# A change to a kernel

A Trainium2 kernel in Tile. Each change is traced through the code before it is run; then its result is given, and at the end why.

## The inputs

From the reference program:

~~~python
D_MODEL = 1024
BATCH = 1
SEQ = 512
DEPTH = 2
HEAD_DIM = 64
ROPE_THETA = 500000.0
Q_BLOCK = 128
NORM_EPS = 1e-6
SSD_D_INNER = D_MODEL
SSD_HEAD_DIM = 64
SSD_HEADS = SSD_D_INNER // SSD_HEAD_DIM
SSD_GROUPS = 2
SSD_STATE = 128
SSD_CONV = 4
SSD_CHUNK = 128
SSD_CONV_CH = SSD_D_INNER + 2 * SSD_GROUPS * SSD_STATE
SB_HEADS = 8
SB_WIDTH = SB_HEADS * HEAD_DIM
DSA_HEADS = 8
DSA_KV_HEADS = 2
DSA_WIDTH = DSA_HEADS * HEAD_DIM
DSA_KV_WIDTH = DSA_KV_HEADS * HEAD_DIM
IDX_HEADS = 8
IDX_DIM = 64
DSA_MAX_TOPK = 256
N_BRANCH = 3
MLP_HIDDEN = 4 * D_MODEL
IN_SPLITS = (
    SSD_D_INNER,
    SSD_CONV_CH,
    SSD_HEADS,
    SB_WIDTH, SB_WIDTH, SB_WIDTH,
    DSA_WIDTH, DSA_KV_WIDTH, DSA_KV_WIDTH,
    IDX_HEADS * IDX_DIM, IDX_DIM, IDX_HEADS,
    N_BRANCH * D_MODEL,
)
IN_WIDTH = sum(IN_SPLITS)
kernel_name = "hybrid_ssd_stickbreak_dsa_block"
_drawn_inputs = setup_inputs
def setup_inputs(seed: int = 0) -> dict:
    key = jax.random.key(seed)
    ks = jax.random.split(key, 24)
    f32 = jnp.float32
    def nrm(k, shape, scale):
        return jax.random.normal(k, shape, f32) * scale
    dt = jnp.exp(jax.random.uniform(ks[10], (DEPTH, SSD_HEADS), f32)
                 * (math.log(0.1) - math.log(0.001)) + math.log(0.001))
    return {
        "x": nrm(ks[0], (BATCH, SEQ, D_MODEL), 1.0),
        "c": nrm(ks[1], (BATCH, D_MODEL), 1.0),
        "norm1_w": 1.0 + nrm(ks[2], (DEPTH, D_MODEL), 0.05),
        "ada_w": nrm(ks[3], (DEPTH, D_MODEL, 6 * D_MODEL), 0.5 * D_MODEL ** -0.5),
        "ada_b": nrm(ks[4], (DEPTH, 6 * D_MODEL), 0.02),
        "w_in": nrm(ks[5], (DEPTH, D_MODEL, IN_WIDTH), D_MODEL ** -0.5),
        "conv_w": nrm(ks[6], (DEPTH, SSD_CONV, SSD_CONV_CH), SSD_CONV ** -0.5),
        "conv_b": nrm(ks[7], (DEPTH, SSD_CONV_CH), 0.02),
        "dt_bias": dt + jnp.log(-jnp.expm1(-dt)),
        "a_log": jnp.log(jax.random.uniform(ks[8], (DEPTH, SSD_HEADS), f32, 1.0, 16.0)),
        "d_skip": 1.0 + nrm(ks[9], (DEPTH, SSD_HEADS), 0.1),
        "ssd_norm_w": 1.0 + nrm(ks[11], (DEPTH, SSD_D_INNER), 0.05),
        "w_br_ssd": nrm(ks[12], (DEPTH, SSD_D_INNER, D_MODEL), SSD_D_INNER ** -0.5),
        "w_br_sb": nrm(ks[13], (DEPTH, SB_WIDTH, D_MODEL), SB_WIDTH ** -0.5),
        "w_br_dsa": nrm(ks[14], (DEPTH, DSA_WIDTH, D_MODEL), DSA_WIDTH ** -0.5),
        "w_out": nrm(ks[15], (DEPTH, D_MODEL, D_MODEL), D_MODEL ** -0.5),
        "norm2_w": 1.0 + nrm(ks[16], (DEPTH, D_MODEL), 0.05),
        "w_up": nrm(ks[17], (DEPTH, D_MODEL, MLP_HIDDEN), D_MODEL ** -0.5),
        "w_down": nrm(ks[18], (DEPTH, MLP_HIDDEN, D_MODEL), MLP_HIDDEN ** -0.5),
        "final_norm_w": 1.0 + nrm(ks[19], (D_MODEL,), 0.05),
    }
def setup_inputs(seed=0):
    import zlib
    import numpy as np
    out = dict(_drawn_inputs(seed))
    spreads = {}
    factors = {'conv_b': 8.0, 'd_skip': 3.793, 'ssd_norm_w': 4.854}
    for name, (base, spread) in spreads.items():
        noise = np.random.default_rng([zlib.crc32(name.encode()), seed]).standard_normal(out[name].shape)
        drawn = base * np.exp(spread * noise) if base else spread * noise
        out[name] = __import__('jax').numpy.asarray(drawn.astype(out[name].dtype))
    for name, factor in factors.items():
        out[name] = (out[name] * factor).astype(out[name].dtype)
    return out
~~~

## The kernel

This version passes the check below. Parts that the changes do not touch are left out, as marked.

~~~python
import math
from contextlib import ExitStack
import numpy as np
import concourse.bass as bass
import concourse.tile as tile
from concourse import mybir
from concourse._compat import with_exitstack
F32 = mybir.dt.float32
F32R = mybir.dt.float32r
AF = mybir.ActivationFunctionType
ALU = mybir.AluOpType
PSUM = bass.MemoryType.PSUM
DRAM = bass.MemoryType.DRAM
P = 128
T = 512
D = 1024
NK = 8
# ... lines 18 to 47 left out
M_SH1, M_SC1, M_G1, M_SH2, M_SC2, M_G2 = 0, 8, 16, 24, 32, 40
PAIR = [(0, P), (P, P)]
# ... lines 50 to 52 left out
        self.job, self.k0, self.nk, self.first, self.last = job, k0, nk, first, last
        self.left = 0
        self.H = None
# ... lines 56 to 61 left out
ALL = slice(0, T)
HALVES = [slice(0, T // 2), slice(T // 2, T)]
class Job:
    def __init__(self, name, src, nk, cols, ms, rhs, evac, need=(), kbase=0, dve=1.3, pre=None, halves=False,
                 each=False, step=4):
        self.name, self.src, self.nk, self.cols, self.ms = name, src, nk, cols, ms
        self.rhs, self.evac, self.need, self.pre = rhs, evac, need, pre
        self.kbase, self.dve, self.halves, self.each, self.step = kbase, dve, halves, each, step
        self.ps = self.fin = None
        self.bank = None
        self.open = self.left = 0
    def pieces(self):
        return [Piece(self, k0, min(self.step, self.nk - k0), k0 == 0, k0 + self.step >= self.nk)
                for k0 in range(0, self.nk, self.step)]
    def units(self, fin):
        self.fin = fin
        ps = self.pieces()
        cs = HALVES if self.halves else [ALL]
        self.left = len(cs)
        return [Unit(p, c) for c in cs for p in ps]
def paired(fin, a, b):
    a.fin = b.fin = fin
    a.left = b.left = 2
    ps = a.pieces() + b.pieces()
# ... lines 86 to 89 left out
    def __init__(self, name, nk, form, lhs, tiles, evac, by_parts=False, need=(), pre=None):
        super().__init__(name, None, nk, [], range(tiles), None, evac, need=need, dve=0.65, pre=pre, step=2)
        self.form, self.lhs, self.by_parts = form, lhs, by_parts
        self.ps = None
    def units(self, fin):
        self.fin = fin
        ps = self.pieces()
# ... lines 97 to 105 left out
class Stream:
    def __init__(self, fin, name, gen, need=(), weight=1.0, slack=0.0):
        self.fin, self.name, self.gen, self.need, self.weight, self.slack = fin, name, gen, tuple(need), weight, slack
        self.used = self.at = 0.0
        self.val = None
    def ready(self):
        return all(n in self.fin for n in self.need)
# ... lines 113 to 123 left out
def tile_trunk(ctx: ExitStack, tc: tile.TileContext, io, out, depth=DEPTH):
# ... lines 125 to 127 left out
    xp = ctx.enter_context(tc.tile_pool(name="xp", bufs=8))
    ap_ = ctx.enter_context(tc.tile_pool(name="ap", bufs=8))
    wp = ctx.enter_context(tc.tile_pool(name="wp", bufs=2))
    pa = ctx.enter_context(tc.tile_pool(name="pa", bufs=28))
    tf = ctx.enter_context(tc.tile_pool(name="tf", bufs=15))
    sm = ctx.enter_context(tc.tile_pool(name="sm", bufs=8))
    yp = ctx.enter_context(tc.tile_pool(name="yp", bufs=2))
    ad = ctx.enter_context(tc.tile_pool(name="ad", bufs=2))
    psp = ctx.enter_context(tc.tile_pool(name="psp", bufs=1, space=PSUM))
    drp = ctx.enter_context(tc.tile_pool(name="drp", bufs=2, space=DRAM))
    def tmp():
        return tf.tile([P, T], F32, name="tmp", tag="tmp")
    def hl():
        return (pa.tile([P, T], F32R, name="paH", tag="pa"), pa.tile([P, T], F32R, name="paL", tag="pa"))
# ... lines 142 to 145 left out
    def qk_bank():
        return psp.tile([P, T], F32, name="qk", tag="qk", bufs=2)
    def tr_bank():
        return psp.tile([P, T], F32, name="tr", tag="tr", bufs=2)
# ... lines 150 to 153 left out
    def split(src, H, L):
        act.copy(H, src)
        dve.tensor_sub(L, src, H)
    def full():
        return pa.tile([P, T], F32, name="paF", tag="pa")
    def mm3(ps, a, b, start, stop):
        pe.matmul(ps, a[0], b[0], start=start, stop=False)
        pe.matmul(ps, a[0], b[1], start=False, stop=False)
        pe.matmul(ps, a[1], b[0], start=False, stop=stop)
# ... lines 163 to 188 left out
    ones, ident, causal = (fixed(P) for i in range(3))
# ... lines 190 to 215 left out
    for i, nm, src in ((0, "ada_b", io["ada_b"].rearrange("l (r c) -> (l r) c", c=P)),
                       (0, "norm1_w", io["norm1_w"].rearrange("l (r c) -> (l r) c", c=P)),
                       (0, "norm2_w", io["norm2_w"].rearrange("l (r c) -> (l r) c", c=P)),
                       (1, "ssd_norm_w", io["ssd_norm_w"].rearrange("l (r c) -> (l r) c", c=P)),
                       (1, "conv_b", io["conv_b"].rearrange("l (r c) -> (l r) c", c=P)),
                       (2, "conv_w", io["conv_w"].rearrange("l j (r c) -> (l j r) c", c=P))):
# ... lines 222 to 232 left out
    def vec(nm, l=0, per=None):
# ... lines 234 to 236 left out
    mod = [fixed(48) for l in range(depth)]
    def ada_sum(l, u, a):
        ps = tr_bank()
# ... lines 240 to 248 left out
        ps = qk_bank()[:, 0:W]
# ... lines 250 to 266 left out
    def ada(l, name, units, pool_, tag, pace):
        wv = io["ada_w"][l].rearrange("(k p) c -> p k c", p=P)
        late = None
        for u in units:
            a = pool_.tile([P, T], F32, name="aacc", tag=tag or "aacc", bufs=None if tag else 1)
            for k in range(NK):
                raw = pool_.tile([P, T], F32, name="araw", tag=tag or "araw")
                sync.dma_start(raw, wv[:, k, u * T:(u + 1) * T])
                if k == 0:
                    act.activation(a, raw, AF.Identity, scale=cs[:, 0:1])
                else:
                    dve.scalar_tensor_tensor(a, raw, cs[:, k:k + 1], a, op0=ALU.mult, op1=ALU.add)
                t = yield 0, 0.66
                if pace:
                    yield after(clock["pe"] + pace)
                if k == 2 and late is not None:
                    yield after(late[2])
                    ada_sum(l, *late[:2])
                    yield 0.5, 0.8
                    yield done(f"{name}.{late[0]}")
                    late = None
            late = (u, a, t)
        if late is not None:
            yield after(late[2])
            ada_sum(l, *late[:2])
            yield 0.5, 0.8
            yield done(f"{name}.{late[0]}")
    def rstd_cols(s_, r_, q_):
        dve.tensor_scalar(s_, s_, 1.0 / D, EPS, op0=ALU.mult, op1=ALU.add)
        act.activation(r_, s_, AF.Ln)
        act.activation(r_, r_, AF.Exp, scale=-0.5)
        dve.tensor_mul(q_, r_, r_)
        dve.tensor_mul(q_, q_, s_)
        dve.tensor_scalar(q_, q_, -0.5, 1.5, op0=ALU.mult, op1=ALU.add)
        dve.tensor_mul(r_, r_, q_)
    xin = [None] * 4
    xt = [xp.tile([P, T], F32, name="x", tag="x") for _ in range(NK)]
    x2 = io["x"].rearrange("o t d -> (o t) d")
    xs4, xr4, xq4 = fixed(4), fixed(4), fixed(4)
    for tb in range(NTB):
        xin[tb] = wp.tile([P, 1024], F32, name="xin", tag="wH" if tb % 2 else "wL")
        sync.dma_start(xin[tb], x2[tb * P:(tb + 1) * P, :])
        q = tf.tile([P, 2, T], F32, name="xsq", tag="xsq", bufs=2)
        act.activation(q.rearrange("p a b -> p (a b)"), xin[tb], AF.Square, accum_out=xs4[:, tb:tb + 1])
    load_vectors()
    for k in range(NK):
        ps = qk_bank()
        for tb in range(NTB):
            pe.transpose(ps[:, tb * P:(tb + 1) * P], xin[tb][:, k * P:(k + 1) * P], ident)
        if k % 2:
            act.copy(xt[k], ps)
        else:
            dve.tensor_copy(xt[k], ps)
    class SumSq:
        def __init__(self):
            self.acc = None
            self.kept = {}
        def tile(self, key, c):
            if c == ALL:
                return tmp()
            if key not in self.kept:
                self.kept[key] = tmp()
            return self.kept.pop(key) if c == HALVES[1] else self.kept[key]
        def add(self, src, c=ALL, key=None):
            q = self.tile(("q", key), c)
            act.activation(q[:, c], src[:, c], AF.Square)
            if self.acc is None:
                self.acc = q
            else:
                dve.tensor_add(self.acc[:, c], self.acc[:, c], q[:, c])
    def exp_ln_set():
        tc.keep_in_program_order(act.preload_act_table_set("natural_log_exp_and_others"))
    def rstd_tile():
        return tf.tile([P, T], F32, name="rstd", tag="rstd", bufs=1)
    def rstd_of(rs, ss, scale, c=ALL):
        ps = qk_bank()[:, c]
        pe.matmul(ps, ones, ss.acc[:, c], start=True, stop=True)
        r, m, q = [ss.tile(n, c)[:, c] for n in "rmq"]
        act.activation(r, ps, AF.Ln, bias=eps, scale=scale)
        dve.tensor_scalar(m, ps, scale, EPS, op0=ALU.mult, op1=ALU.add)
        act.activation(r, r, AF.Exp, scale=-0.5)
        act.activation(q, r, AF.Square)
        dve.tensor_mul(q, q, m)
        dve.tensor_scalar(q, q, -0.5, 1.5, op0=ALU.mult, op1=ALU.add)
        dve.tensor_mul(rs[:, c], r, q)
    class Modulated:
        u = {}
        def __init__(self):
            self.H = [ap_.tile([P, T], F32R, name="aH", tag="aH") for _ in range(NK)]
            self.L = [ap_.tile([P, T], F32R, name="aL", tag="aL") for _ in range(NK)]
        def add(self, k, rs, A, sh, c=ALL):
            if c == HALVES[0]:
                self.u[k] = tmp()
            u = (tmp() if c == ALL else self.u[k])[:, c]
            dve.scalar_tensor_tensor(u, xt[k][:, c], A[:, k:k + 1], rs[:, c], op0=ALU.mult, op1=ALU.mult)
            act.activation(self.H[k][:, c], u, AF.Identity, bias=sh[:, k:k + 1])
            dve.scalar_tensor_tensor(self.L[k][:, c], u, sh[:, k:k + 1], self.H[k][:, c],
                                     op0=ALU.add, op1=ALU.subtract)
    def split_form(p):
# ... lines 366 to 372 stand in the diff
            return
        H, L = (wp.tile([P, 1024], F32R, name=n, tag=n)[:, :p.nk * T] for n in ("wH", "wL"))
        with tc.high_priority():
            split(src, H, L)
        p.H, p.L = ([X[:, k * T:(k + 1) * T] for k in range(p.nk)] for X in (H, L))
    def product(u):
        p = u.p
        j = p.job
        if j.ps is None:
            if j.pre is not None:
                j.pre()
            j.ps = {}
        for i in range(u.c.start, u.c.stop):
            if i not in j.ps:
                j.ps[i] = psp.tile([P, T], F32, name="dn", tag="dn", bufs=4)
            for k in range(p.nk):
                kk = p.k0 + k
                a = [X[:, i * P:(i + 1) * P] for X in j.lhs(kk)]
                mm3(j.ps[i], a, (p.H[k], p.L[k]), kk == 0, kk == j.nk - 1)
            if p.last:
# ... lines 393 to 395 left out
        if p.last:
            j.left -= 1
            if j.left == 0:
                j.fin.add(j.name)
    def emit_split(p):
        j = p.job
# ... lines 402 to 404 left out
        w = sum(n for _, n in j.cols)
        n = p.nk * w
        raw = wp.tile([P, 1024], F32, name="raw", tag="raw")
        rv = raw[:, :n].rearrange("p (k c) -> p k c", k=p.nk)
        o = 0
        k0 = j.kbase + p.k0
        for c0, m in j.cols:
            sync.dma_start(rv[:, :, o:o + m], j.src[:, k0:k0 + p.nk, c0:c0 + m])
            o += m
        if p.keep:
            w *= 2
            parts = [hl() for _ in range(0, n, w)]
        else:
            w = n
            parts = [(wp.tile([P, 1024], F32R, name="wH", tag="wH"), wp.tile([P, 1024], F32R, name="wL", tag="wL"))]
        p.H, p.L = [], []
        with tc.high_priority():
            for i, (H, L) in enumerate(parts):
                src = raw[:, i * w:(i + 1) * w]
                act.copy(H[:, :w], src)
                dve.tensor_sub(L[:, :w], src, H[:, :w])
                p.H += [H[:, k:k + n // p.nk] for k in range(0, w, n // p.nk)]
                p.L += [L[:, k:k + n // p.nk] for k in range(0, w, n // p.nk)]
    def emit_mm(u, ks):
        p, c = u.p, u.c
        j = p.job
# ... lines 431 to 433 left out
        if j.ps is None:
            if j.pre is not None:
                j.pre()
            j.ps = [(j.bank[i] if j.bank else acc_bank)() for i in range(len(j.ms))]
        XH, XL = j.rhs()
        for k in ks:
            kk = p.k0 + k
            for i, (o, m) in enumerate(j.ms):
                a = (p.H[k][:, o:o + m], p.L[k][:, o:o + m])
                mm3(j.ps[i][:m, c], a, (XH[kk][:, c], XL[kk][:, c]), kk == 0, kk == j.nk - 1)
        if ks[-1] < p.nk - 1:
            return
        p.left -= 1
        if p.last:
            j.left -= 1
        if p.last and (j.each or j.left == 0):
            clock["job"] = j
            with tc.high_priority():
                for i in range(len(j.ms)):
                    if j.each:
# ... lines 454 to 456 left out
            clock["job"] = None
        if p.last and j.left == 0 and j.open == 0:
            j.fin.add(j.name)
    clock = {"pe": 0.0, "dve": 0.0, "job": None}
    waiting = []
    def later(f, lat=1.8):
        j = clock["job"]
        j.open += 1
        waiting.append((max(clock["pe"], clock["dve"]) + lat, j, f))
    def run(items, ahead=2, step=2):
# ... lines 467 to 471 left out
        def look(n):
            nonlocal more
            while more and sum(isinstance(q, Unit) for q in queue) < n:
                q = next(items, None)
                if q is None:
                    more = False
                else:
                    queue.append(q)
# ... lines 480 to 483 left out
        def advance(x):
            try:
                v = x.gen.send(x.val)
            except StopIteration:
                live.remove(x)
                x.fin.add(x.name)
# ... lines 490 to 493 left out
            elif v[0] == "done":
                x.fin.add(v[1])
            elif v[0] == "at":
# ... lines 497 to 502 left out
        while True:
            look(1)
            if queue and isinstance(queue[0], Stream):
                live.append(queue.pop(0))
# ... lines 507 to 514 left out
            if due and due[0] <= clock["pe"]:
                waiting.remove(due)
                clock["job"] = due[1]
                with tc.high_priority():
                    due[2]()
                clock["job"] = None
                due[1].open -= 1
                if due[1].open == 0:
                    due[1].fin.add(due[1].name)
                continue
            u = queue[0] if queue else None
            job = u.p.job if u else None
            blocked = u is not None and job.ps is None and any(n not in job.fin for n in job.need)
            ready = [x for x in live if x.ready()]
            for x in ready:
                if x.used is None:
                    x.used = min((z.used / z.weight for z in live if z.used is not None), default=0.0) * x.weight
# ... lines 532 to 535 left out
            if u is None or blocked:
                t = [due[0]] if due else []
                t += [max(x.at, clock["dve"] - x.slack - 8.5) for x in ready]
                assert t, (job and job.name, [(x.name, x.need) for x in live])
                clock["pe"] = max(clock["pe"], min(t) + 1e-6)
                continue
            if done_k == 0:
                i = n = 0
                while len(held) < ahead:
                    look(i + 1)
                    us = [q for q in queue if isinstance(q, Unit)]
                    if i >= len(us):
                        break
                    if us[i].p.H is None:
                        emit_split(us[i].p)
                        held.append(us[i].p)
# ... lines 552 to 558 stand in the diff
            ks = list(range(done_k, min(done_k + step, u.p.nk)))
            w = (u.c.stop - u.c.start) / (len(job.ms) if isinstance(job, Rows) else T)
            on_pe(0.66 * len(ks) * len(job.ms) * w)
            done_k = ks[-1] + 1
            if done_k == u.p.nk:
                done_k = 0
                queue.pop(0)
                if u.p.last:
                    on_dve(job.dve * len(job.ms) * w)
            emit_mm(u, ks)
            if done_k == 0 and u.p in held:
                held.remove(u.p)
    o2 = out.rearrange("o t d -> (o t) d")
    late = []
    def begin(l):
        ly = {"A1": fixed(8), "A2": fixed(8),
              "h": Modulated(), "rs": rstd_tile()}
# ... lines 576 to 584 stand in the diff
        st = {}
        last = l + 1 == depth
        xd = drp.tile([P, NK, T], F32, name="xd")
        def h_of():
            return lys[l]["h"].H, lys[l]["h"].L
        cw = fixed(48)
        cb = fixed(12)
        snh = fixed(8)
        dtb = fixed(1)[:16, :]
        alog = fixed(1)[:16, :]
        dsk = fixed(1)[:16, :]
        def vectors():
# ... lines 597 to 599 left out
            nc.gpsimd.dma_start(dtb, io["dt_bias"][l].rearrange("(h o) -> h o", o=1))
            nc.gpsimd.dma_start(alog, io["a_log"][l].rearrange("(h o) -> h o", o=1))
            nc.gpsimd.dma_start(dsk, io["d_skip"][l].rearrange("(h o) -> h o", o=1))
        def rope(ps, H, L, scale=None):
            a = tmp()
            b = tmp()
# ... lines 606 to 610 left out
            if scale is None:
                act.copy(H[:r], a[:r])
# ... lines 613 to 625 left out
        def evac_misc(i, ps):
            iH, iL = hl()
            s8 = st["dt"] = tf.tile([16, T], F32, name="s8", tag="rstd", bufs=1)
            act.activation(s8, ps[96:112, :], AF.Identity, bias=dtb)
            w32 = tmp()
            act.activation(w32[0:32, :], ps[64:96, :], AF.Copy, scale=8.0 ** -0.5)
            rope(ps[0:64, :], iH, iL)
            act.copy(iH[64:128, :], iH[0:64, :])
            act.copy(iL[64:128, :], iL[0:64, :])
            st["ik"] = ((iH, iH), (iL, iL))
            def post():
                pt = tr_bank()
                for tb in range(1, 4):
                    pe.transpose(pt[:, (tb - 1) * 8:tb * 8], w32[0:8, tb * P:(tb + 1) * P], ident[:8, :8])
                dve.tensor_copy(iwT, pt[:, 0:24].rearrange("p (a b) -> p a b", a=3))
            later(post)
        def dtprep():
            dsr = fixed(8)[:16, :]
            dve.tensor_scalar(dsr, selm, dsk, None, op0=ALU.mult)
            pt = tr_bank()
            selT = tmp()[:16, :P]
            sync.dma_start(selT, io["k_sel"])
# ... lines 648 to 653 left out
            e = tmp()[:16, :]
            u = tmp()[:16, :]
            g = tmp()[:16, :]
# ... lines 657 to 668 left out
            for c in range(4):
                cs_ = slice(c * P, (c + 1) * P)
                dve.tensor_tensor_scan(out=e[:, cs_], data0=ones[:16, :], data1=u[:, cs_], initial=0.0,
# ... lines 672 to 685 left out
            dg = fixed(64)[:16, :].rearrange("p (a b) -> p a b", a=16)
# ... lines 687 to 700 left out
        def evac_iq(j):
            def f(i, ps):
                H, L = hl()
                rope(ps, H, L)
                iq[2 * j + i] = stack(H, L)
# ... lines 706 to 745 left out
        def evac_hl(key):
            def f(i, ps):
                H, L = hl()
                split(ps, H, L)
                sbt[key[i]] = (stack, twice)[i](H, L)
            return f
        def evac_v(keys):
            def f(i, ps):
                v = tmp()
                act.copy(v, ps)
                def post():
                    pt = tr_bank()
                    for tb in range(NTB):
                        pe.transpose(pt[:, tb * P:(tb + 1) * P], v[:, tb * P:(tb + 1) * P], ident)
                    vt = sbt[keys[i]] = full()
                    act.copy(vt, pt)
                later(post)
            return f
        def sbatt():
# ... lines 765 to 812 left out
            def fin(j, po):
# ... lines 814 to 849 left out
        def evac_dq(j):
            def f(i, ps):
                H, L = hl()
                rope(ps, H, L, 0.125)
                dq[2 * j + i] = stack(H, L)
            return f
        def evac_dkv(i, ps):
            if i == 0:
                H, L = hl()
# ... lines 859 to 862 left out
        def dsa():
# ... lines 864 to 895 left out
            def fin(tb, g, po):
# ... lines 897 to 940 left out
        def conv_silu(ps, ch, new=None):
# ... lines 942 to 951 left out
        def evac_bc(g):
            def f(i, ps):
                u = conv_silu(ps, 8 + 2 * i + g, full)
                sd["BC"[i], g] = u
                def post():
                    pt = tr_bank()
                    if i == 0:
                        for c in range(4):
                            pe.transpose(pt[:, c * P:(c + 1) * P], u[:, c * P:(c + 1) * P], ident)
                        bt = sd["Bt", g] = full()
                        act.copy(bt, pt)
                    else:
                        B = sd["B", g]
                        for c in range(4):
                            cs_ = slice(c * P, (c + 1) * P)
                            pe.matmul(pt[:, cs_], B[:, cs_], u[:, cs_], start=True, stop=True)
                        cbt = tf.tile([P, T], F32, name="cbt", tag="cbt", bufs=2)
                        act.copy(cbt, pt)
                        sd["CBT", g] = cbt
                later(post, 1.9)
            return f
        def evac_xs(qd):
            def f(i, ps):
                sd["xs", 2 * qd + i] = conv_silu(ps, 2 * qd + i)
# ... lines 976 to 979 left out
            def f(i, ps):
                ch = 2 * qd + i
                if ch == 0:
                    yz[0] = yp.tile([P, 4, T], F32, name="yz0", tag="yH")
                    yz[1] = yp.tile([P, 4, T], F32, name="yz1", tag="yL")
                th = tmp()
                act.activation(th, ps, AF.Tanh, scale=0.5)
                dve.scalar_tensor_tensor(yz[ch // 4][:, ch % 4, :], th, 1.0, ps, op0=ALU.add, op1=ALU.mult)
            return f
        def ssd():
# ... lines 990 to 1080 left out
            def fin(qd, q, m):
# ... lines 1082 to 1123 left out
        def gate_job(b, mp, need=()):
# ... lines 1125 to 1128 left out
                    t = tgs[b, 2 * mp + i] = tf.tile([P, T], F32, name="tg", tag="tg", bufs=2)
# ... lines 1130 to 1153 left out
        def fin_ssd():
            yield need("ssd")
            for ch in range(8):
                H, L = hl()
                src = yz[ch // 4][:, ch % 4, :]
                act.activation(H, src, AF.Identity, scale=snh[:, ch:ch + 1])
                dve.scalar_tensor_tensor(L, src, snh[:, ch:ch + 1], H, op0=ALU.mult, op1=ALU.subtract)
                yf.append((H, L))
                yield 0, 0.7
            exp_ln_set()
            st["rs"] = rstd_tile()
            rstd_of(st["rs"], sst["ss"], 0.25 / D)
            yield 0.9, 2.0
        def br_ssd(mp):
            def evac(i, ps):
                m = 2 * mp + i
                t = tmp()
                dve.scalar_tensor_tensor(t, tgs[0, m], 1.0, ps, op0=ALU.add, op1=ALU.mult)
                dve.tensor_mul(t, t, st["rs"])
                dve.tensor_add(t, t, mg[m])
                h = ap_.tile([P, T], F32R, name="aH", tag="aH")
                lo = ap_.tile([P, T], F32R, name="aL", tag="aL")
# ... lines 1176 to 1179 left out
            return Job(f"bssd{mp}", w_bs, 8, [(mp * 256, 256)], PAIR,
                       lambda: ([a[0] for a in yf], [a[1] for a in yf]), evac, need=["fin"], dve=2.5)
        ss2 = SumSq()
        h2 = Modulated.__new__(Modulated)
        h2.H, h2.L = mH, mL
        def out_pre(mp):
            if mp == 0:
                for k in range(NK):
                    xt[k] = xp.tile([P, T], F32, name="x", tag="x")
                    sync.dma_start(xt[k], xd[:, k, :])
            if mp == 3:
                exp_ln_set()
                st["rs2"] = rstd_tile()
                scale_of(l, lys[l]["A2"], M_SC2, "norm2_w")
        def norm2(c):
            rstd_of(st["rs2"], ss2, 1.0 / D, c)
            late.extend(lambda k=k: h2.add(k, st["rs2"], lys[l]["A2"], mod[l][:, M_SH2:M_SH2 + 8], c) for k in range(NK))
        def out_job(mp):
            def evac(i, ps, c=ALL):
                m = 2 * mp + i
                dve.scalar_tensor_tensor(xt[m][:, c], ps[:, c], mod[l][:, M_G1 + m:M_G1 + m + 1], xt[m][:, c],
                                         op0=ALU.mult, op1=ALU.add)
                ss2.add(xt[m], c, m)
                if m == NK - 1:
                    norm2(c)
            return Job(f"out{mp}", w_o, 8, [(mp * 256, 256)], PAIR, lambda: (mH, mL), evac,
                       pre=lambda: out_pre(mp), need=[f"ada.{7 if mp == 3 else 5}"], each=mp >= 2)
        def spill_x():
            for k in range(NK):
                sync.dma_start(xd[:, k, :], xt[k])
        def qk_job(j, need=()):
            return Job(f"qk{j}", w_in, 8, [(C_SBQ + P * j, P), (C_SBK + P * j, P)], PAIR, h_of,
                       evac_hl([("q", j), ("k", j)]), need=need, dve=0.6)
        def v_job(j, need=()):
            return Job(f"v{j}", w_in, 8, [(C_SBV + P * j, 256)], PAIR, h_of, evac_v([("v", j), ("v", j + 1)]),
                       need=need, dve=0.6)
        def dq_job(j, need=()):
            return Job(f"dq{j}", w_in, 8, [(C_DQ + P * j, 64), (C_DQ + 256 + P * j, 64),
                                           (C_DQ + P * j + 64, 64), (C_DQ + 256 + P * j + 64, 64)],
                       PAIR, h_of, evac_dq(j), need=need, dve=2.4)
        def bc_job(g, need=()):
            return Job(f"bc{g}", w_in, 8, [(C_XBC + D + g * P, P), (C_XBC + D + 256 + g * P, P)], PAIR, h_of,
                       evac_bc(g), need=need, dve=3.9)
        def xs_job(qd, need=()):
            return Job(f"xs{qd}", w_in, 8, [(C_XBC + qd * 256, 256)], PAIR, h_of, evac_xs(qd), need=need, dve=2.7)
        def z_job(qd, need=()):
            return Job(f"z{qd}", w_in, 8, [(C_Z + qd * 256, 256)], PAIR, h_of, evac_z(qd), need=need, dve=0.7)
        def iq_job(j):
            return Job(f"iq{j}", w_in, 8, [(C_IQ + 256 * j, 256)], PAIR, h_of, evac_iq(j), dve=2.4)
        def misc_job():
            return Job("misc", w_in, 8, [(C_IK, 96), (C_DT, 16)], [(0, 112)], h_of, evac_misc, dve=2.4, pre=spill_x if l else None)
        def add(jobs):
            for j in jobs:
                yield from j.units(fin)
        def pair(a, b):
            b.bank = [po_bank, qk_bank]
            return paired(fin, a, b)
        if l == 0:
            jobs = [iq_job(0), misc_job(), iq_job(1)]
            for j in jobs:
                j.step = 2
            jobs[2].bank = [pair_bank, pair_bank]
            us = [j.units(fin) for j in jobs]
            for i in range(4):
                yield lambda i=i: start(i)
                yield us[0][i]
                if i == 3:
                    yield spill_x
# ... lines 1248 to 1258 stand in the diff
        def dkv_job(j, need=()):
            return Job("dkv", w_in, 8, [(C_DK, 256)], PAIR, h_of, evac_dkv, need=need, dve=2.2)
        kinds = {"v": v_job, "qk": qk_job, "ga": lambda m, need: gate_job(0, m, need), "gb": lambda m, need: gate_job(1, m, need),
                 "gc": lambda m, need: gate_job(2, m, need), "dkv": dkv_job, "dq": dq_job, "bc": bc_job, "xs": xs_job, "z": z_job}
        plain = {"iq": iq_job, "bsb": br_sb, "bdsa": br_dsa, "bssd": br_ssd, "out": out_job}
        def named(n, needs=()):
            k, i = n.rstrip("0123456789"), int(n[len(n.rstrip("0123456789")):] or 0)
            j = plain[k](i) if k in plain else kinds[k](i, needs)
            j.dve = DVE_US.get(k, j.dve)
# ... lines 1268 to 1274 stand in the diff
            xtd = drp.tile([P, 2 * NTB, T], F32, name="xtd")
            xtok = {}
            rowb = {}
            sqs = fixed(8).rearrange("p (a b) -> p a b", a=4)
            s4, r4, q4 = fixed(4), fixed(4), fixed(4)
# ... lines 1280 to 1292 stand in the diff
                        sync.dma_start(t, src[i * T:(i + 1) * T].rearrange("(o d) -> o d", o=1).broadcast_to([P, T]))
            def to_tokens(tb, i):
                ps = tr_bank()
                for m in range(4):
                    pe.transpose(ps[:, m * P:(m + 1) * P], xt[4 * i + m][:, tb * P:(tb + 1) * P], ident)
                t = tmp()
                act.copy(t, ps)
                sync.dma_start(xtd[:, 2 * tb + i, :], t)
            def behind(t, src):
                act.copy(t[:, 0:1], src[:, 0:1])
            def back(tb):
                for i in range(2):
                    t = xtok[tb, i] = xp.tile([P, T], F32, name="xtok", tag="x")
                    behind(t, y[3, 0])
                    sync.dma_start(t, xtd[:, 2 * tb + i, :])
            def plus(key, i, src):
                if (key, i) not in y:
                    y[key, i] = at_whole() if key < 5 else tf.tile([P, T], F32, name="acb", tag="acb", bufs=6)
                    act.copy(y[key, i], src)
                else:
                    dve.tensor_add(y[key, i], y[key, i], src)
            def squares(tb, d):
                act.activation(tmp(), xf[tb, d], AF.Square, accum_out=sqs[:, tb, d:d + 1])
            def final(tb, d):
                t = slice(tb, tb + 1)
                s_, r_, q_ = s4[:, t], r4[:, t], q4[:, t]
                dve.tensor_add(s_, sqs[:, tb, 0:1], sqs[:, tb, 1:2])
                rstd_cols(s_, r_, q_)
                for i in (1 - d, d):
                    o = xf[tb, i]
# ... lines 1323 to 1327 left out
            def so_far(i):
# ... lines 1329 to 1333 left out
                add_(4, 7)
                add_(7, 5)
                for n, tb, d in ((2, i, 0), (4, 2 + i, 0), (3, i, 1), (7, 2 + i, 1)):
                    o = xf[tb, d] = y[n, i]
                    dve.tensor_mul(o, o, rowb["g", d])
                    dve.tensor_add(o, o, xtok[tb, d])
            def evac_plain(d):
                def f(tb, ps):
                    t = tmp()
# ... lines 1343 to 1353 stand in the diff
                us = {}
                R = {}
                def evac_up(mp, us=us, end=end):
                    def f(i, ps):
                        r = us["r", mp, i] = tmp()
                        act.activation(r, ps, AF.Relu)
                        act.activation(r, r, AF.Square)
                        if end:
                            u = us["u", mp, i] = hl()
                            split(r, *u)
                            return
                        if i == 0:
                            return
                        r1, r2 = us["r", mp, 0], r
                        aa = pa.tile([P, T], F32R, name="paA", tag="pa")
                        aH, aL = aa[:, 0:V], aa[:, V:]
                        (bH, bL), (cH, cL), (dH, dL) = (hl() for _ in range(3))
                        c_, d_ = tmp(), tmp()
                        S = c_[:, 0:V], c_[:, V:], d_[:, 0:V], d_[:, V:]
                        split(r1[:, 0:V], aH, aL)
                        split(r2, bH, bL)
                        dve.tensor_add(S[0], r1[:, V:], r2[:, V:])
                        dve.tensor_sub(S[1], S[0], r1[:, 0:V])
                        split(c_, cH, cL)
                        dve.tensor_sub(S[2], r1[:, 0:V], r1[:, V:])
                        dve.tensor_sub(S[3], r2[:, 0:V], S[1])
                        split(d_, dH, dL)
                        us["a11", mp] = aH, aL
                        us["a12", mp] = bH[:, 0:V], bL[:, 0:V]
                        us["a22", mp] = bH[:, V:], bL[:, V:]
                        for m in range(4):
                            us[f"s{m + 1}", mp] = [X[:, m % 2 * V:m % 2 * V + V] for X in ((dH, dL) if m // 2 else (cH, cL))]
                    return f
                def fetch(e, d, h, R=R, us=us, g0=g0, n=n):
                    k = min(2, n - 2 * h)
                    if h == 0:
                        R[e, d] = yp.tile([P, 4, T], F32, name="rd", tag="yL" if e else "yH")
# ... lines 1391 to 1393 left out
                    sync.dma_start(r,
                                   w_dn[:, e, g0 + 2 * h:g0 + 2 * h + k, d * T:(d + 1) * T])
# ... lines 1396 to 1406 left out
                ups = [Job(f"up{g0 + mp}", w_up, 8, [((g0 + mp) * 256, 256)], PAIR, lambda: (h2.H, h2.L), evac_up(mp), dve=1.7)
                       for mp in range(n)]
                uu = list(pair(*ups[:2]) if first else add(ups[:2])) + list(add(ups[2:]))
                order = ([(e, d, h) for d in range(2) for h in range(2) for e in range(2)] if end else
                         [(0, 0, 0), (1, 1, 0), (0, 1, 0), (0, 0, 1), (1, 1, 1), (0, 1, 1), (1, 0, 0), (1, 0, 1)])
                slots = 8 if first else 2
                for i, u in enumerate(uu):
                    yield u
                    if end and i == 0:
                        yield rows_of
                        yield from (lambda tb=tb: back(tb) for tb in range(NTB))
                    if end and i in (3, 4):
# ... lines 1419 to 1425 left out
                    for m in range(*got):
                        yield lambda o=order[m], fetch=fetch: fetch(*o)
                        if m in (5, 7) and not end:
                            yield lambda h=(m - 5) // 2, t3=t3: t3(h)
                def evac_of(m):
                    def f(i, ps):
                        for a in {1: (1, 2), 6: (1,)}.get(m, (m,)):
                            plus(a, i, ps)
                    return f
                if end:
                    half_ = [(0, 0), (1, 0), (0, 1), (1, 1)]
# ... lines 1437 to 1443 stand in the diff
                def raw_(e, d, R=R):
                    return lambda h: R[e, d, h]
                prods = [(1, raw_(0, 0), "a11"), (2, raw_(1, 0), "a12"), (6, t2, "s2"), (7, raw_(0, 1), "s3"),
# ... lines 1447 to 1498 stand in the diff
            lys[0] = begin(0)
            with tc.high_priority():
                rstd_cols(xs4, xr4, xq4)
                dg = tmp()
                dve.tensor_tensor(out=dg.rearrange("p (t c) -> p t c", t=4),
                                  in0=ident.unsqueeze(1).to_broadcast([P, 4, P]),
                                  in1=xr4.unsqueeze(2).to_broadcast([P, 4, P]), op=ALU.mult)
                ps = tr_bank()
                pe.matmul(ps, ones, dg, start=True, stop=True)
                act.copy(lys[0]["rs"], ps)
            ada_first(0)
        ly = lys[0]
        with tc.high_priority():
            scale_of(0, ly["A1"], M_SC1, "norm1_w", slice(2 * i, 2 * i + 2))
            for k in range(2 * i, 2 * i + 2):
                ly["h"].add(k, ly["rs"], ly["A1"], mod[0][:, M_SH1:M_SH1 + 8])
        if i < 3:
            ada_first(i + 1)
        else:
            sync.dma_start(cosT, io["k_cos"])
            sync.dma_start(sinT, io["k_sin"])
            nc.gpsimd.dma_start(selm, io["k_selm"])
    def items():
        for l in range(depth):
            yield from layer(l, lys)
    run(items())
def shape_constants():
# ... lines 1526 to 1529 left out
    k_cos = np.ones((P, T), np.float32)
# ... lines 1531 to 1543 left out
_INS = ["x", "c", "norm1_w", "ada_w", "ada_b", "w_in", "conv_w", "conv_b", "dt_bias", "a_log", "d_skip",
        "ssd_norm_w", "w_br_ssd", "w_br_sb", "w_br_dsa", "w_out", "norm2_w", "w_up", "w_down", "final_norm_w"]
def kernel(**inputs):
    import concourse.bacc as _bacc
    from concourse.bass_utils import run_bass_kernel_spmd as _run
    nc = _bacc.Bacc("TRN2", target_bir_lowering=False, num_devices=1)
    arrays, io = {}, {}
    given = {n: np.ascontiguousarray(inputs[n]) for n in _INS}
    given.update(shape_constants())
    for name, a in given.items():
        arrays[f"in_{name}_dram"] = a
        io[name] = nc.dram_tensor(f"in_{name}_dram", a.shape, mybir.dt.from_np(a.dtype), kind="ExternalInput").ap()
    out = nc.dram_tensor("out_0_dram", (1, T, D), F32, kind="ExternalOutput").ap()
    with tile.TileContext(nc, auto_bufs=True) as tc:
        tile_trunk(tc, io, out)
    r = _run(nc, [arrays], core_ids=[0])
    return r.results[0]["out_0_dram"]
~~~

## The check

Each version is built for the chip and then run in the instruction-level simulator with its race detector on. The run must end, and the outputs must be finite and agree with the reference within bounds. A version can fail by a data race, a semaphore race, a deadlock, NaN or inf, wrong values, a read of memory that it has not written, or a refusal by the build. The simulator fills memory that was never written with NaN and refuses most reads of bytes that still belong to an earlier tile. Tile gives a tile its slot at its first write; tiles of one tag take their slots in the order in which the code first writes them, while other ready work may be reordered; a deadlock over slots is found when the kernel is built.

## Change 1, to the kernel above

~~~diff
--- before.py
+++ after.py
@@ -366,7 +366,7 @@
         j = p.job
         src = j.form(p.k0 // 2)
         if p.keep:
-            p.H, p.L = ([ap_.tile([P, T], F32R, name=n, tag=n) for _ in range(p.nk)] for n in ("aH", "aL"))
+            p.H, p.L = ([wp.tile([P, T], F32R, name=n, tag=n, bufs=8) for _ in range(p.nk)] for n in ("kH", "kL"))
             with tc.high_priority():
                 for k in range(p.nk):
                     split(src[:, k * T:(k + 1) * T], p.H[k], p.L[k])
@@ -552,7 +552,7 @@
                         n += 1
                         on_dve(1.03)
                     i += 1
-                if n:
+                if n or job.ps is None:
                     for f in late:
                         f()
                     del late[:]
@@ -576,9 +576,6 @@
         return ly
     def scale_of(l, A, m, w, c=slice(0, 8)):
         dve.scalar_tensor_tensor(A[:, c], mod[l][:, m:m + 8][:, c], 1.0, vec(w, l, 8)[:, c], op0=ALU.add, op1=ALU.mult)
-    def norm1(l, ly, ss, c):
-        rstd_of(ly["rs"], ss, 1.0 / D, c)
-        late.extend(lambda k=k: ly["h"].add(k, ly["rs"], ly["A1"], mod[l][:, M_SH1:M_SH1 + 8], c) for k in range(NK))
     def layer(l, lys):
         fin = set()
         w_in = io["w_in"][l].rearrange("(k p) c -> p k c", p=P)
@@ -1248,11 +1245,10 @@
                     yield vectors
                 for u in us[1:]:
                     yield u[i]
-            yield Stream(fin, "ada", ada(0, "ada", [4, 5, 8, 9, 6, 7, 10, 11], ad, None, 5.0), ['sb.0'], 0.9, -3.5)
         else:
-            fin.update(f"ada.{u}" for u in range(12))
             yield vectors
             yield from pair(iq_job(0), misc_job())
+        yield Stream(fin, "ada", ada(l, "ada", [4, 5, 8, 9, 6, 7, 10, 11], ad, None, 5.0), ['sb.0'], 0.9, -3.5)
         for x in (("dt", dtprep(), ['misc', 'iq1']), ("scores", scores(), ['iq1'], 1.0, -1.0), ("topk", topk(), ['qk0'], 1.0, 0.0), ("sb", sbatt(), (), 1.4, 1.0),
                   ("dsa", dsa(), (), 0.2, 5.0), ("ssd", ssd(), ["dt", "dsa"], 1.4, 0.0), ("prep", prep_ssd(), ["ssd.go"], 0.8, 2.0), ("fin", fin_ssd(), (), 1.0, 6)):
             yield Stream(fin, *x)
@@ -1268,7 +1264,9 @@
             return j
         yield from add([named(*((n,) if isinstance(n, str) else n)) for n in ORDER if l or n != "iq1"])
         yield from pair(out_job(2), out_job(3))
-        def last_mlp():
+        def mlp():
+            if not last:
+                yield Stream(fin, "next", ada(l + 1, "next", [2, 3, 0, 1], ad, None, 5.0))
             w_up = io["w_up"][l].rearrange("(k p) c -> p k c", p=P)
             w_dn = io["w_down"][l].rearrange("(k e p) c -> p e k c", p=P, e=2)
             V = T // 2
@@ -1280,13 +1278,17 @@
             y = {}
             xf = {}
             def rows_of():
+                assert "ada.11" in fin
                 ps = tr_bank()
                 pe.transpose(ps[:NK, :P], mod[l][:, M_G2:M_G2 + 8], ident)
                 g = tmp()[:NK, :P]
                 act.copy(g, ps[:NK, :P])
                 gd = drp.tile([NK, P], F32, name="gd")
                 sync.dma_start(gd, g)
-                for nm, tag, src in (("f", "cbt", io["final_norm_w"]), ("g", "tg", gd.rearrange("k p -> (k p)"))):
+                rows_ = [("g", "tg", gd.rearrange("k p -> (k p)"))]
+                if last:
+                    rows_.append(("f", "cbt", io["final_norm_w"]))
+                for nm, tag, src in rows_:
                     for i in range(2):
                         t = rowb[nm, i] = tf.tile([P, T], F32, name="rowb", tag=tag, bufs=2)
                         behind(t, y[3, 0])
@@ -1343,11 +1345,49 @@
                     dve.tensor_mul(t, ps, rowb["g", d])
                     dve.tensor_add(xf[tb, d], xf[tb, d], t)
                     squares(tb, d)
-                    if d == 0:
+                    if not last:
+                        to_channels(tb, d)
+                        if d == 1:
+                            norm_next(tb)
+                    elif d == 0:
                         dve.tensor_mul(xf[tb, d], xf[tb, d], rowb["f", d])
                     else:
                         final(tb, d)
                 return f
+            def to_channels(tb, d):
+                if tb == d == 0:
+                    for k in range(NK):
+                        xt[k] = xp.tile([P, T], F32, name="x", tag="x")
+                ps = tr_bank()
+                for m in range(4):
+                    pe.transpose(ps[:, m * P:(m + 1) * P], xf[tb, d][:, m * P:(m + 1) * P], ident)
+                for m in range(4):
+                    o = xt[4 * d + m][:, tb * P:(tb + 1) * P]
+                    if m % 2:
+                        act.copy(o, ps[:, m * P:(m + 1) * P])
+                    else:
+                        dve.tensor_copy(o, ps[:, m * P:(m + 1) * P])
+            def norm_next(tb):
+                t = slice(tb, tb + 1)
+                ly = lys[l + 1]
+                dve.tensor_add(s4[:, t], sqs[:, tb, 0:1], sqs[:, tb, 1:2])
+                rstd_cols(s4[:, t], r4[:, t], q4[:, t])
+                if tb % 2 == 0:
+                    ly["dg"] = tmp()
+                dg = ly["dg"][:, tb % 2 * P:(tb % 2 + 1) * P]
+                dve.tensor_scalar(dg, ident, r4[:, t], None, op0=ALU.mult)
+                if tb % 2:
+                    c = HALVES[tb // 2]
+                    ps = qk_bank()[:, c]
+                    pe.matmul(ps, ones, ly["dg"][:, 0:T // 2], start=True, stop=True)
+                    act.copy(ly["rs"][:, c], ps)
+                    late.extend(lambda k=k: ly["h"].add(k, ly["rs"], ly["A1"], mod[l + 1][:, M_SH1:M_SH1 + 8], c)
+                                for k in range(NK))
+            def last_pre():
+                exp_ln_set()
+                if not last:
+                    lys[l + 1] = begin(l + 1)
+                    scale_of(l + 1, lys[l + 1]["A1"], M_SC1, "norm1_w")
             g0 = 0
             for n in (4, 4, 4, 4):
                 first, end = g0 == 0, g0 + n == 16
@@ -1437,7 +1477,8 @@
                     for d in range(2):
                         yield from add([Rows(f"p{d}", 8, lambda m, d=d, R=R: R[half_[m][0], d, half_[m][1]],
                                              lambda kk, us=us: us["u", 2 * half_[kk // 2][1] + kk % 2, half_[kk // 2][0]], 4,
-                                             evac_plain(d), by_parts=d == 1, pre=exp_ln_set if d else None)])
+                                             evac_plain(d), by_parts=d == 1, pre=last_pre if d else None,
+                                             need=["next"] if d and not last else ())])
                     return
                 def lhs(nm, us=us):
                     return lambda k: us[nm, k]
@@ -1447,52 +1488,7 @@
                          (5, t1, "s1"), (4, t4, "a22"), (3, raw_(1, 1), "s4")]
                 yield from add([Rows(f"p{m}.{g0}", n, form, lhs(a), 2, evac_of(m)) for m, form, a in prods])
                 g0 += n
-        w_up = io["w_up"][l].rearrange("(k p) c -> p k c", p=P)
-        w_dn = io["w_down"][l].rearrange("(k p) c -> p k c", p=P)
-        if last:
-            yield from last_mlp()
-            return
-        yield Stream(fin, "next", ada(l + 1, "next", [2, 3, 0, 1, 4, 5, 8, 9, 6, 7, 10, 11], pa, "pa", 2.0))
-        ss = SumSq()
-        def dn_pre():
-            exp_ln_set()
-            lys[l + 1] = begin(l + 1)
-            scale_of(l + 1, lys[l + 1]["A1"], M_SC1, "norm1_w")
-        for qt in range(4):
-            u = {}
-            def evac_up(mp, u=u):
-                def f(i, ps):
-                    m = 2 * mp + i
-                    if m % 4 == 0:
-                        u["H", m // 4] = yp.tile([P, 4, T], F32R, name="uH", tag="yH")
-                        u["L", m // 4] = yp.tile([P, 4, T], F32R, name="uL", tag="yL")
-                    r = tmp()
-                    act.activation(r, ps, AF.Relu)
-                    act.activation(r, r, AF.Square)
-                    split(r, u["H", m // 4][:, m % 4, :], u["L", m // 4][:, m % 4, :])
-                return f
-            ups = [Job(f"up{qt}{mp}", w_up, 8, [(qt * D + mp * 256, 256)], PAIR, lambda: (h2.H, h2.L), evac_up(mp), dve=0.6)
-                   for mp in range(4)]
-            yield from pair(*ups[:2]) if qt == 0 else add(ups[:2])
-            yield from add(ups[2:])
-            downs = []
-            for mp in range(4):
-                def evac_dn(i, ps, c=ALL, mp=mp, qt=qt):
-                    m = 2 * mp + i
-                    dve.scalar_tensor_tensor(xt[m][:, c], ps[:, c], mod[l][:, M_G2 + m:M_G2 + m + 1], xt[m][:, c],
-                                             op0=ALU.mult, op1=ALU.add)
-                    if qt == 3:
-                        ss.add(xt[m], c, m)
-                        if m == NK - 1:
-                            norm1(l + 1, lys[l + 1], ss, c)
-                end = qt == 3 and mp == 3
-                downs.append(Job(f"dn{qt}{mp}", w_dn, 8, [(mp * 256, 256)], PAIR,
-                                 lambda u=u: ([u["H", k // 4][:, k % 4, :] for k in range(8)],
-                                              [u["L", k // 4][:, k % 4, :] for k in range(8)]),
-                                 evac_dn, kbase=8 * qt, dve=1.3, each=qt == 3 and mp >= 2,
-                                 need=["next"] if end else ["ada.11"], pre=dn_pre if end else None))
-            yield from add(downs[:2])
-            yield from pair(*downs[2:]) if qt == 3 else add(downs[2:])
+        yield from mlp()
     lys = {}
     def start(i):
         if i == 0:
~~~

### Trace

1. The hunks, in order.
- a. `split_form`, `p.keep` branch: `p.H`, `p.L` move from pool `ap_` (tags "aH", "aL") to pool `wp`, new tags "kH", "kL", `bufs=8`, shape [P, T] F32R.
- b. `run`: the `late` list is also flushed when `job.ps is None`.
- c. `norm1` is removed.
- d. The "ada" stream (units 4, 5, 8, 9, 6, 7, 10, 11, pool `ad`) now runs in every layer; `fin.update(f"ada.{u}")` goes.
- e. `last_mlp` becomes `mlp`; layer 0 starts stream "next" with units [2, 3, 0, 1] in pool `ad`.
- f. `rows_of`: an assert on "ada.11"; the "f" rows (tag "cbt") only when `last`.
- g. `evac_plain` gains `to_channels` (tag "x", `tr_bank`) and `norm_next` ("tmp", `qk_bank`, "rstd", "aH", "aL"); `last_pre` is new.
- h. `Rows` p1 gets `pre=last_pre` and `need=["next"]`.
- i. The old layer-0 MLP is removed; both layers call `mlp()`.

2. Hunk a, size of the new tags. One tile is 512 × 4 = 2048 bytes per partition. Two tags × 8 slots × 2048 = 32768 bytes, 32 KiB. `p.keep` is already read in `emit_split`, and its `Rows` branch exists in the passing code. The lines that set it (97 to 105) are left out. The diff passes `by_parts=d == 1` to `Rows`, and its hunk a edits this branch.

3. Existing SBUF use, in KiB per partition, from printed tags.
- `xp` "x": 8 × 2 = 16.
- `ap_` "aH", "aL": 2 × 8 × 2 = 32.
- `wp` "raw", "wH", "wL": 3 × 2 × 4 = 24.
- `pa`: 28 × 2 = 56.
- `tf` "tmp": 15 × 2 = 30; "xsq" [P, 2, T]: 2 × 4 = 8; "rstd" 2; "cbt" 4; "tg" 4; "acb" 6 × 2 = 12. Sum 60.
- `yp` "yH", "yL" [P, 4, T]: 8 KiB per tile; with `bufs=2`, 2 × 2 × 8 = 32.
- `ad`: "aacc" 2, "araw" 4. Sum 6.
Total 16 + 32 + 24 + 56 + 60 + 32 + 6 = 226, without `sm`, `fixed`, `cosT`, `sinT`.

4. That total disagrees with a passing kernel. The Trainium skill, page "SBUF — State Buffer", gives 224 KiB active per partition and about 208 KiB after the descriptor scratch. The context is opened with `auto_bufs=True`, and calls such as `bufs=None if tag else 1` separate fixed counts from pool defaults, so pool defaults cannot all be realised at once as a static sum. The Trainium skill does not say how `auto_bufs` sizes tags. What the printed lines show: the demand already sits at or above capacity, and the change adds 32 KiB with an explicit `bufs=8`. Does anything shrink? The removed MLP used "yH", "yL", "pa", "tmp", "wH", "wL", all of which remain in `mlp`. No tag disappears.

5. Is the demand real at that point of the run? At p1 in layer 0 the live set is: 8 `us["u"]` pairs in "pa" (16 tiles, 32 KiB), R tiles in "yH"/"yL" (two of 8 KiB, 16), `y`/`xf` 8 tiles, `rowb` "g" 4 KiB, new `xt` 16, next `Modulated` 32, kept pieces 32, plus "tmp". Peaks of other tags come from the attention phases and stay reserved if tags hold slots for the pool's life. An extra 32 KiB in `wp` is not covered by any saving in step 4.

6. Why the move was needed. With "aH"/"aL", p1's kept pieces (8 + 8) would hold all slots while `ly["h"].add` writes the next H, L after tb = 1. With "kH"/"kL", the next H, L take slots of `mH`, `mL`, whose last readers are the final `up` jobs, emitted before p0. No slot cycle on "aH"/"aL" remains.

7. Hunk g, tag "x", 8 slots. `back(tb)` fills `xtok[tb, i]`, 4 × 2 = 8 tiles, after old `xt` was read by `to_tokens`. `to_channels(0, 0)` creates 8 new `xt` and first writes `xt[0..3]` in p0's first evacuation. That needs four `xtok` released. Their readers are in `so_far(i)`: `dve.tensor_add(o, o, xtok[tb, d])`; i = 0 reads (0,0), (2,0), (0,1), (2,1), i = 1 reads the other four. `evac_plain` reads `xf[tb, d]`, so `so_far(0)` is emitted before evacuation (0, 0), freeing four slots. `xt[4..7]` are first written at (0, 1), after (1, 0) has needed `so_far(1)`. The slots are available in emission order.

8. `to_channels` legality. Four fp32 transposes fill one bank, 4 × 128 = 512 columns. ScalarE and VectorE copy from that bank alternately. The Trainium skill, page "PSUM — Partial Sum Buffer", says two engines on one bank and quadrant collide even as readers; both accesses are to one tile under Tile's bank tracking, which serialises them. Shapes are [128, 128] on both sides; `xt[4d+m]` column block tb gets channels 512d + 128m, the inverse of `to_tokens`.

9. `norm_next`. `sqs[:, tb, 0]` is written in p0, `sqs[:, tb, 1]` by `squares(tb, 1)` just before. `lys[l + 1]` is set in `last_pre`, p1's `pre`, ahead of any d = 1 evacuation. tb = 0 writes `dg[:, 0:128]`, tb = 1 `dg[:, 128:256]`; the matmul reads 0:256, all written, giving `rs[:, 0:256]`. tb = 2, 3 repeat for 256:512. `c` is a local of each call, so the lambdas bind correctly. "rstd" has one slot; `st["rs2"]` was last read before the `up` jobs finished.

10. Hunks d, e, h. `mod[1]` columns 0:16 come from units 0 to 3; `scale_of` reads 8:16 after `need=["next"]`, the shift columns likewise. Layer 1's G1, SH2, SC2, G2 come from its own "ada" stream, guarded by `need=[f"ada.{7 if mp == 3 else 5}"]`; SH2 is units 6, 7, SC2 units 8, 9, which precede 7 in the order. G2 rests on the assert: eight units × 8 steps × pace 5.0 is about 320 clock units from 'sb.0', and the last chunk starts after three MLP chunks. The removed wait `need=["ada.11"]` becomes a possible build-time assert. "aacc" has one slot: the new accumulator's write at k = 0 is emitted before `ada_sum` of the previous one at k = 2; with `bufs=1` this ordering already builds for layer 0's stream, so the builder resolves it there. "next" beside an unfinished "ada" in layer 0 would press further on that slot.

11. Hunk b. At layer 1's first unit `job.ps is None`, so both halves of `late` are emitted before `emit_mm` reads `h_of()`. `spill_x` in `misc_job` reads `xt` after all eight `to_channels` calls wrote it. No read precedes its write.

12. Weighing. The data flow of hunks b to i closes on printed lines. The open item is hunk a: 32 KiB of fixed slots added to a layout whose printed sum already exceeds the usable partition, with nothing released. That is met at build time, ahead of any run, and is independent of schedule. Second comes a slot deadlock on "x" or "aacc", third the "ada.11" assert, itself a refusal. The forecast is a refusal by the build for lack of SBUF space.

Verdict before the run: the build refuses it (chance of passing: 24 in 100).

### Result

The version passed the check. It also gave the right result on a Trainium2 chip.

## Why change 1 passed

A near version read memory that it had not written, or went out of bounds:

~~~text
RuntimeError: Attempt to read data for sbuf tensor aH_9184 (id: 1453) accessed memory that's potentially conflicting with
  - at_7204 (line 143, id: 1132)
~~~

From that version to this one:

~~~diff
--- before.py
+++ after.py
@@ -553,5 +553,5 @@
                         on_dve(1.03)
                     i += 1
-                if n:
+                if n or job.ps is None:
                     for f in late:
                         f()
~~~

The riskiest access is layer 1's first read of `ly["h"].H` and `.L`. `norm_next` does not write them. It only queues the writes with `late.extend(lambda k=k: ly["h"].add(...))`, and they are emitted only where `run` empties `late`.

With `if n:` that needs a unit that splits a new piece. The look-ahead `while len(held) < ahead` likely split layer 1's first two pieces during p1, so `n` is 0 at the first unit of `pair(iq_job(0), misc_job())`. `emit_mm` then reads `h_of()` before the queued writes it needs are emitted.

Tile gives a slot at the first write, so the near version's read of `aH_9184` met bytes still owned by `at_7204`, likely an `at_whole()` tile holding `y`. The message names the two tiles, not the instruction.

`if n or job.ps is None:` empties `late` at each job's first unit, before `emit_mm`, so both halves are written first. The rule comes from the code and the message: a queued write must be emitted before its first reader.

`if n:` also stands in the kernel before change 1. There a split likely followed each half's `late.extend` in time; the unit order of paired jobs is left out.

No space refusal, slot deadlock or "ada.11" assert occurred, and the chip run gave the right result.

The trace in hindsight. Steps 4, 5 and 12 went wrong. Step 3's sum of 226 KiB recounts correctly, but it exceeds the 224 KiB partition for a kernel that builds. Step 4 saw that it "disagrees with a passing kernel" and that `auto_bufs=True` is set, yet concluded "the demand already sits at or above capacity". Step 12 forecast on that sum.

The unchecked assumption is step 5's "stay reserved if tags hold slots for the pool's life". Step 5's own live set adds to 32 + 16 + 16 + 4 + 16 + 32 + 32 = 148 KiB before "tmp", below 208.

Step 6 likely errs: the near version's message shows `aH_9184` conflicting with `at_7204`, so there the previous holder is an `at` tile, likely a `y` tile, not `mH`. Its claim that the move was needed is untested: no run shown keeps the pieces on "aH"/"aL" beside the next layer's H and L, and `norm_next` only queues `ly["h"].add` after tb = 1.

Step 11 reached the deciding line and closed it correctly, without asking what `n` is there. The faults ranked second and third are absent from the passing version.

To carry over. When a static sum of pool tags already exceeds SBUF for a kernel that builds with `auto_bufs=True`, it cannot support a forecast of no space; compare the tiles live at the point of the new allocation instead. When a change moves where writes are queued in a deferred list, check that the flush condition holds before the first reader is emitted.
